# A change to a kernel

A Trainium2 kernel in raw Bass. Each change is traced through the code before it is run; then its result is given, and at the end why.

## The inputs

From the reference program:

~~~python
D_MODEL = 1024
BATCH = 1
SEQ = 512
DEPTH = 1
HEAD_DIM = 64
BRANCH_W = D_MODEL // 4
N_BRANCH = 4
N_HEADS = BRANCH_W // HEAD_DIM
SC_K = 3
SB_BLOCK = 128
SSM_GROUPS = 2
SSM_STATE = 64
SSM_CONV_K = 4
SSM_CHUNK = 256
SSM_CONV_DIM = BRANCH_W + 2 * SSM_GROUPS * SSM_STATE
MOBA_BLOCK = 256
MOBA_TOPK = 3
MOBA_QCHUNK = 128
SEQ_MULTIPLE = 256
FFN_HIDDEN = ((8 * D_MODEL + 3 * 256 - 1) // (3 * 256)) * 256
RMS_EPS = 1e-6
W_A_IN = 3 * BRANCH_W
W_B_IN = 3 * BRANCH_W
W_C_IN = BRANCH_W + SSM_CONV_DIM + N_HEADS
W_D_IN = 3 * BRANCH_W
W_G_IN = N_BRANCH * D_MODEL
IN_SPLITS = [W_A_IN, W_A_IN + W_B_IN, W_A_IN + W_B_IN + W_C_IN,
             W_A_IN + W_B_IN + W_C_IN + W_D_IN]
N_IN = W_A_IN + W_B_IN + W_C_IN + W_D_IN + W_G_IN
CHUNK = 64
EPS = 1e-6
ATT_HEADS = 16
ATT_KV_HEADS = 2
ATT_GROUP = ATT_HEADS // ATT_KV_HEADS
ATT_WIDTH = ATT_HEADS * HEAD_DIM
KV_WIDTH = ATT_KV_HEADS * HEAD_DIM
WINDOW = 128
WINDOW_CHUNKS = WINDOW // CHUNK
ROPE_THETA = 500000.0
def setup_inputs(seed=0):
    out = dict(first_inputs(seed))
    for name, value in second_inputs(seed + 1).items():
        if name != "x":
            out[name + "_2"] = value
    return out
def setup_inputs(seed=0):
    import zlib
    import numpy as np
    out = dict(_drawn_inputs(seed))
    spreads = {}
    factors = {'ssm_conv_b': 4.486,
     'ssm_norm_g': 6.155,
     'norm2_g': 4.616,
     'final_g': 2.75,
     'norm_g_2': 3.039,
     'b_merge_2': 24.563,
     'att_sinks_2': 64.0,
     'sg_b_2': 2.889,
     'sg_ln_g_2': 8.0,
     'sg_ln_b_2': 28.96}
    for name, (base, spread) in spreads.items():
        noise = np.random.default_rng([zlib.crc32(name.encode()), seed]).standard_normal(out[name].shape)
        drawn = base * np.exp(spread * noise) if base else spread * noise
        out[name] = __import__('jax').numpy.asarray(drawn.astype(out[name].dtype))
    for name, factor in factors.items():
        out[name] = (out[name] * factor).astype(out[name].dtype)
    return out
~~~

## The kernel

This version passes the check below. Parts that the changes do not touch are left out, as marked.

~~~python
import numpy as np
import concourse.bass as bass
from concourse import mybir
from contextlib import ExitStack
SEQ, DM = 512, 1024
P = 128
KD = DM // P
TT = SEQ // P
HEADS, DH = 4, 64
BW = HEADS * DH
FFN = 2816
FT = FFN // P
# ... lines 13 to 15 left out
UC = 256
# ... lines 17 to 40 left out
def build_program(nc, x, par, cst1, cst2a, w_in, w_branch, w_o, w_gu, w_down, w_in2, sg_w, sg_b, ln_g,
# ... lines 42 to 47 left out
    with ctx:
# ... lines 49 to 52 left out
        def sem(name):
            if name not in sems:
                sems[name] = ctx.enter_context(nc.semaphore(name))
            return sems[name]
        raw = place("raw", [P, 2, 8, UC], 0)
        whi = place("whi", [P, 2, 8, UC], 16, f32r)
        wlo = place("wlo", [P, 2, 8, UC], 32, f32r)
# ... lines 60 to 62 left out
        xT = place("xT", [P, KD, SEQ], 60)
        hh = place("hh", [P, KD, SEQ], 76, f32r)
        hl = place("hl", [P, KD, SEQ], 92, f32r)
# ... lines 66 to 124 left out
        r1 = place("r1", [P, SEQ], Z0 + 44)
        r2 = place("r2", [P, SEQ], Z0 + 46)
        cs2 = place("cs2", [P, 2, SEQ], 48)
        lng = place("lng", [P, DM], 52)
        lnb = place("lnb", [P, DM], 56)
        ath = place("ath", [P, KD, SEQ], Z0, f32r)
        atl = place("atl", [P, KD, SEQ], Z0 + 16, f32r)
# ... lines 132 to 134 left out
        rope_q = place("rope_q", [P, 2, SEQ], Z0 + 32)
        rope_t = place("rope_t", [P, 2, SEQ], Z0 + 36)
        rope_s = place("rope_s", [P, 2, SEQ], Z0 + 40)
        za_e = place("za_e", [P, 2, SEQ], Z0 + 12)
        y2 = place("y2", [P, KD, SEQ], Z0 + 48)
        q2 = place("q2", [P, 4, SEQ], Z0 + 48)
# ... lines 141 to 146 left out
        att_t = place("att_t", [P, SEQ], Z0 + 80)
# ... lines 148 to 173 left out
        def pcol(name, i, n=1):
            return prm[:, PAR[name][0] + i:PAR[name][0] + i + n]
# ... lines 176 to 197 left out
        half_c = sml[:, 232:252]
        less_sink = sml[:, 132:148]
        one_of_32 = sml[:, 252:256]
        G = [ctx.enter_context(nc.psum_tensor(f"gemm{i}", [P, 512], f32)) for i in range(2)]
        gemm23 = ctx.enter_context(nc.psum_tensor("gemm23", [P, 1024], f32))
# ... lines 203 to 209 stand in the diff
            return (mix01, gemm23)[s % 2][:, 448 + 4 * i:448 + 4 * i + 2]
        def w_from(s):
            return 64 if s % TT == 0 else 0
        def za_tile(m):
            return za[:, m % 4, :] if m < 6 else za_last[:, m - 6, :]
        def as_f32(ap):
            return ap.bitcast(f32)
# ... lines 217 to 241 left out
        n_ga = n_vs + 4
        n_uz = n_ga + 8
# ... lines 244 to 246 left out
        def tiles_before(n):
            return 2 * n + 2 * min(max(n - n_b0, 0), N_B)
        def bank_of(T):
            return G[T % 2] if tiles_before(n_qz + 2) <= T < tiles_before(n_ga + 1) else G[T % 4]
# ... lines 251 to 258 left out
        def _(sp):
# ... lines 260 to 294 left out
            def swap_rows(q, k):
                for half, whole in ((qs, q), (ks, k)):
                    for to in (0, 64):
                        sp.dma_start(half[to:to + 64, :, :], whole[64 - to:P - to, :, :]).then_inc(sem("swapped"), 16)
# ... lines 299 to 306 left out
                        sp.wait_ge(sem("tile_free"), tiles_before(8))
# ... lines 308 to 310 left out
                        sp.wait_ge(sem("tile_free"), tiles_before(11))
# ... lines 312 to 316 left out
            sp.dma_start(cs2[:, :, :], cst2a.rearrange("p (a s) -> p a s", a=2)).then_inc(sem("c2_in"), 16)
# ... lines 318 to 321 left out
            for n0, part, h0 in ffn_units:
                stream(n0, part, lambda u, slot: [(cols(w_gu, (u + h0) * P + c, P), raw[:, slot, :, at:at + P])
                                                  for c, at in ((0, 0), (FFN, P))])
                half = part // 2
# ... lines 326 to 339 left out
            def swap_rotary(p):
                sp.wait_ge(sem("tile_free"), tiles_before(n_qz + 2 * p) + 2)
                for r in (0, 64):
                    for a, b in ((0, 8), (8, 0)):
                        sp.dma_start(rope_t[r + a:r + a + 8, :, :], rope_s[r + b:r + b + 8, :, :]).then_inc(sem("rope_in"), 16)
            for p in range(4):
                for j, c0 in enumerate((I2_Q, I2_ZA)):
# ... lines 347 to 349 left out
                    if p == 0 and j == 1:
                        sp.wait_ge(sem("tile_free"), tiles_before(n_e0) + 1)
                        for r in (0, 64):
                            for a, b in ((0, 8), (8, 0)):
                                for kv in range(2):
                                    sp.dma_start(rope_t[r + a:r + a + 8, kv, :], rope_s[64 * kv + b:64 * kv + b + 8, 0, :])\
                                        .then_inc(sem("rope_in"), 16)
# ... lines 357 to 377 left out
        def _(pool):
            def rest(n, s, with_b=False):
# ... lines 380 to 383 left out
                for j in range(2):
                    for k in (0, 4):
                        a = lambda t: t[:, s, k:k + 4, j * P:(j + 1) * P]
                        last = nc.gpsimd.tensor_tensor(a(wlo), a(raw), as_f32(a(whi)), ALU.subtract)
# ... lines 388 to 395 left out
            for j in range(2):
# ... lines 397 to 400 left out
                for k in (0, 4):
                    a = lambda t: t[:, 0, k:k + 4, j * P:(j + 1) * P]
                    last = nc.gpsimd.tensor_tensor(a(wlo), a(raw), as_f32(a(whi)), ALU.subtract)
# ... lines 404 to 410 left out
        for h in range(HEADS):
            for slots, st in (((25 + 2 * h, 26 + 2 * h, 27 + 2 * h), "mo"), ((34 + 3 * h, 36 + 3 * h, 37 + 3 * h), "st")):
                for i, at in enumerate(slots):
                    step = (f"{st}{i + 1}", h)
                    if i == 2:
                        MIX.setdefault(at, []).insert(0, step)
                    else:
                        MIX.setdefault(at, []).append(step)
        def run_mix(stages, slot):
            for name, *args in MIX.get(slot, []):
                stages[name](*args)
# ... lines 422 to 428 stand in the diff
                    pe.wait_ge(sem("tile_free"), free_before(T) if isinstance(T, int) else Tv - 3)
                else:
# ... lines 431 to 449 stand in the diff
                pe.wait_ge(sem("tile_free"), free_before(T))
                pe.wait_ge(sem("hi_done"), n + 1)
                pe.wait_ge(sem("lo_done"), 2 * n + 2)
                for i in range(per_bank):
                    t = i if per_bank == TT else (T % 2) * per_bank + i
                    o = bank[:, i * w_cols:(i + 1) * w_cols]
                    for k in range(KD):
                        w, tok = slice(c0, c0 + w_cols), slice(t * P, (t + 1) * P)
                        mm(o, hh[:, k, tok], whi[:, s, k, w], start=(k == 0), stop=False)
                        mm(o, hl[:, k, tok], whi[:, s, k, w], start=False, stop=False)
                        last = mm(o, hh[:, k, tok], wlo[:, s, k, w], start=False, stop=(k == KD - 1))
                    if i == per_bank - 1:
# ... lines 462 to 470 stand in the diff
            def turn_in(m):
                pe.wait_ge(sem(f"x_in{m // 2}"), 16)
                for t in range(TT):
                    last = nc.tensor.transpose((G + M)[m][:, t * P:(t + 1) * P], xtm[:, t, m * P:(m + 1) * P], ident)
                last.then_inc(sem("xT_ps"), 1)
            def first_tile():
# ... lines 477 to 483 left out
                for k in range(KD):
# ... lines 485 to 490 left out
                    if k == KD - 1:
                        pe.wait_ge(sem("lo_done"), 1)
                        for i in range(KD - 1):
                            mm(bank[:, :], wlo[:, 0, i, 0:P], hh[:, i, :], start=False, stop=False)
                    pe.wait_ge(sem("h_lo"), k + 1)
                    mm(bank[:, :], whi[:, 0, k, 0:P], hh[:, k, :], start=(k == 0), stop=False)
                    mm(bank[:, :], whi[:, 0, k, 0:P], hl[:, k, :], start=False, stop=False)
                mm(bank[:, :], wlo[:, 0, KD - 1, 0:P], hh[:, KD - 1, :], start=False, stop=True).then_inc(sem("tile_done"), 1)
            def st_dt():
                pe.wait_ge(sem("wdt"), 1)
                for k in range(KD):
                    o = M[0][32 * (k % 4):32 * (k % 4) + 32, :]
                    last = mm(o, wdt[:, k, :], xT[:, k, :], start=(k < 4), stop=(k >= 4), tile_position=(0, 32 * (k % 4)))
# ... lines 504 to 564 left out
                    pe.wait_ge(sem("tile_free"), tiles_before(9))
# ... lines 566 to 601 left out
                    pe.wait_ge(sem("tile_free"), tiles_before(12))
# ... lines 603 to 634 left out
            for n in range(N_A):
                def after(j, n=n):
# ... lines 637 to 698 left out
                pe.wait_ge(sem("tile_free"), tiles_before(n_e0) + 2)
# ... lines 700 to 702 left out
            pos = [0]
            def keys_of(c):
                return (1,) if c == 0 else (0, 1)
            def w_scores(s):
                m, c = s // TT, s % TT
                if s % 8 == 0:
                    pe.wait_ge(sem("q_ready"), s // 8 + 1)
                if s == 0:
                    pe.wait_ge(sem("k_ready"), 1)
                if s == 1:
                    pe.wait_ge(sem("tile_free"), tiles_before(n_qz + 2))
                if s >= 2:
                    pe.wait_ge(sem("w_p"), s - 1)
                kv = m // 4
                for i in range(2):
                    n = 2 * c + i
                    k0 = max(n - 2, 0)
                    lo = 64 * (k0 + 2 - n)
                    for h in range(2):
                        r = slice(64 * h, 64 * h + 64)
                        last = mm(w_bank(s)[64 * i:64 * i + 64, h, lo:192], q2[r, m % 4, n * 64:n * 64 + 64],
                                  k2[r, kv, k0 * 64:n * 64 + 64], start=True, stop=True)
                last.then_inc(sem("w_ps"), 1)
            def w_turn(s):
                m, c = s // TT, s % TT
                pe.wait_ge(sem("w_p"), s + 1)
                if s >= 1:
                    pe.wait_ge(sem("w_pt"), s)
                for h in range(2):
                    for kb_ in keys_of(c):
                        last = nc.tensor.transpose(M[2][:, (2 * h + kb_) * P:(2 * h + kb_ + 1) * P],
                                                   wp[:, s % 3, h, kb_ * P:(kb_ + 1) * P], ident)
                last.then_inc(sem("w_t"), 1)
            def w_values(s):
                m, c = s // TT, s % TT
                pe.wait_ge(sem("w_pt"), s + 1)
                if c == 0 and m >= 1:
                    pe.wait_ge(sem("w_o"), m)
                kv = m // 4
                for h in range(2):
                    for kb_ in keys_of(c):
                        last = mm(M[3][64 * h:64 * h + 64, c * P:(c + 1) * P], v2[:, c - 1 + kb_, kv * DH:(kv + 1) * DH],
# ... lines 745 to 783 stand in the diff
                unit_fm(n_uz + 2 * p)
                if p == 0:
                    pe.wait_ge(sem("vb_ready"), TT)
                    pe.wait_ge(sem("wT_copied"), 2)
# ... lines 788 to 795 left out
                unit_fm(n_uz + 2 * p + 1)
            unit_fm(n_gs)
            unit_fm(n_gs + 1, sgh, sgl, ready=("sg_lo", 0))
# ... lines 799 to 806 left out
            for p in range(4):
                unit_fm(n_o2 + p, y2h, y2l, ready=None if p else ("y2_lo", 0),
                        after=lambda j: turn_out(2 * p + j - 1) if 2 * p + j else None)
# ... lines 810 to 815 left out
        def _(act):
            fn = nc.scalar.activation
            def split(n, i=0):
# ... lines 819 to 827 left out
                fn(a(whi), a(raw), ACT.Copy).then_inc(sem("hi_done"), 1)
# ... lines 829 to 842 left out
            for m in range(KD):
                if m == 2:
                    act.wait_ge(sem("first_raw"), 16)
                    fn(whi[:, 0, :, 0:P], raw[:, 0, :, 0:P], ACT.Copy).then_inc(sem("first_hi"), 1)
                act.wait_ge(sem("xT_ps"), m + 1)
                fn(hh[:, m, :], (G + M)[m][:, :], ACT.Copy, scale=pcol("g1", m)).then_inc(sem("h_hi"), 1)
            act.wait_ge(sem("raw_in0"), 16)
            fn(whi[:, 0, :, P:], raw[:, 0, :, P:], ACT.Copy).then_inc(sem("hi_done"), 1)
            for m in range(4, KD):
                act.wait_ge(sem("h_lo"), m + 1)
                fn(xT[:, m, :], M[m - 4][:, :], ACT.Copy).then_inc(sem("x_kept"), 1)
# ... lines 854 to 860 left out
            fn(ealog, pcol("alog", 0, 4), ACT.Exp).then_inc(sem("ealog"), 1)
            act.preload_act_table_set(EXP_TANH)
            act.wait_ge(sem("c1_in"), 16)
            fn(tri[:, 0:P], t_after, ACT.Copy).then_inc(sem("rounded_consts"), 1)
            fn(tri[:, P:], ones, ACT.Copy).then_inc(sem("rounded_consts"), 1)
# ... lines 866 to 878 left out
            def st_mn(g):
# ... lines 880 to 884 left out
                fn(yh[1][:, g, :], sz[:, g, :], ACT.Copy).then_inc(sem("yc_hi"), 1)
# ... lines 886 to 894 left out
            def st_mo2(h):
# ... lines 896 to 898 left out
                for b, c, a, w in (RUNS[0], RUNS[2]):
                    fn(mpt[:, a:a + w], M[b][:, c:c + w], ACT.Copy).then_inc(sem("mo_pt"), 1)
# ... lines 901 to 910 left out
            def st_st1(h):
# ... lines 912 to 926 left out
                fn(st_h[:, :], stsp[:, :], ACT.Copy).then_inc(sem("st_hi"), 1)
# ... lines 928 to 940 left out
            for n in range(N_A):
                for j in range(2):
# ... lines 943 to 949 left out
                            act.wait_ge(sem("tile_free"), tiles_before(5) + i - 3)
# ... lines 951 to 955 left out
                    if n == 2 and j == 1:
                        for f in range(2):
                            act.wait_ge(sem("ya"), f + 1)
                            fn(yh[0][:, f, :], xa[:, f, :], ACT.Copy).then_inc(sem("ya_hi"), 1)
                        fn(upper_r[:, :], upper, ACT.Copy).then_inc(sem("rounded_consts"), 1)
                    run_mix(stages, 2 * n + j)
            for i in range(N_B):
                n = n_b0 + i
                for j in range(2):
# ... lines 965 to 967 left out
                    act.wait_ge(sem("tile_free"), tiles_before(n) + 2 * j + 1)
                    sigmoid(gt[:, t % 2, :], gt[:, t % 2, :], 0.5).then_inc(sem("gate"), 1)
                    if i // 4 == 3:
                        m = t - 24
                        act.wait_ge(sem("m_sum"), m + 1)
                        fn(mh[:, m, :], merged[:, m, :], ACT.Copy, scale=0.5).then_inc(sem("m_hi"), 1)
                    run_mix(stages, 24 + t)
            for p in range(4):
                for j in range(2):
# ... lines 977 to 979 left out
                    act.wait_ge(sem("tile_free"), tiles_before(n_c0) + m + 1)
                    if m >= 2:
                        act.wait_ge(sem("acc0"), m - 1)
                    fn(hh[:, m, :], xT[:, m, :], ACT.Copy, scale=pcol("g2", m)).then_inc(sem("h2_hi"), 1)
                    fn(sq0[:, m % 2, :], xT[:, m, :], ACT.Square).then_inc(sem("sq0"), 1)
# ... lines 985 to 987 left out
            for f, (n0, part, h0) in enumerate(ffn_units):
# ... lines 989 to 992 left out
                        act.wait_ge(sem("tile_free"), 4 * i + tiles_before(n) + 1)
# ... lines 994 to 999 left out
                for m in range(KD):
# ... lines 1001 to 1003 left out
                    act.wait_ge(sem("tile_free"), tiles_before(n) + m % 2 + 1)
                    if m >= 2:
                        act.wait_ge(sem("acc2"), m - 1)
                    fn(hh[:, m, :], xT[:, m, :], ACT.Copy, scale=fgng[:, m:m + 1]).then_inc(sem("h3_hi"), 1)
                    fn(sq1[:, m % 2, :], xT[:, m, :], ACT.Square)
                    fn(sq2[:, m % 2, :], xT[:, m, :], ACT.Square, scale=pcol("fg", m)).then_inc(sem("sq12"), 1)
# ... lines 1010 to 1012 left out
            link(fn(r1[:, :], M[0][:, :], ACT.Ln, scale=1.0 / DM, bias=pcol("eps", 0)))
            fn(r2[:, :], r1[:, :], ACT.Exp, scale=-1.0).then_inc(sem("rms12"), 1)
            act.wait_ge(sem("rms12"), 1)
            fn(r1[:, :], r1[:, :], ACT.Exp, scale=-0.5).then_inc(sem("rms12"), 1)
# ... lines 1017 to 1019 left out
            pos = [0]
            def w_exp(s):
                act.wait_ge(sem("w_nm"), s + 1)
                b, m = 2 * (s % 3), s // TT
                for h in range(2):
                    p = w_bank(s)[:, h, w_from(s):]
                    fn(p, p, ACT.Exp, bias=wnm[:, b + h:b + h + 1], accum_out=wls[:, b + h:b + h + 1])
                for h in range(2):
                    last = fn(w_cols(s, 1)[:, h:h + 1], pcol("sink", 2 * m + h), ACT.Exp, bias=wnm[:, b + h:b + h + 1])
                last.then_inc(sem("w_e"), 1)
            def w_turned(s):
                act.wait_ge(sem("w_t"), s + 1)
                if s >= 2:
                    act.wait_ge(sem("w_v"), s - 1)
                if s % TT == 0:
                    for h in range(2):
                        last = fn(wpt[:, s % 2, (2 * h + 1) * P:(2 * h + 2) * P], M[2][:, (2 * h + 1) * P:(2 * h + 2) * P], ACT.Copy)
# ... lines 1037 to 1057 stand in the diff
                if m >= 2:
                    act.wait_ge(sem("za"), m - 1)
# ... lines 1060 to 1072 stand in the diff
                            attention_gate(2 * p - 1)
# ... lines 1074 to 1085 stand in the diff
            act.wait_ge(sem("ln_var"), 1)
            fn(lrs, lrs, ACT.Sqrt).then_inc(sem("ln_rs"), 1)
            def gates(n0, buf, i0, bias0):
                for p in range(4):
                    for u in range(2):
                        if n0 != n_ga or p + u > 0:
                            split(n0 + 2 * p + u + 1)
                        if u == 0:
                            for j in range(2):
                                m = 2 * p + j
                                act.wait_ge(sem("tile_free"), tiles_before(n0 + 2 * p) + j + 1)
                                fn(buf[:, j, :], buf[:, j, :], ACT.Sigmoid, bias=pcol("bm", bias0 + m)).then_inc(sem("gm_act"), 1)
                        elif i0:
                            for j in range(2):
                                m = 2 * p + j
                                act.wait_ge(sem("y2_sum"), m + 1)
                                fn(y2h[:, m, :], y2[:, m, :], ACT.Copy).then_inc(sem("y2_hi"), 1)
            gates(n_ga, g2t, 0, 0)
            for p in range(4):
# ... lines 1105 to 1107 left out
                    act.wait_ge(sem("tile_free"), tiles_before(n) + j + 1)
# ... lines 1109 to 1111 left out
                    act.wait_ge(sem("tile_free"), tiles_before(n + 1) + j + 1)
                    fn(zb[:, j, :], zb[:, j, :], ACT.Silu).then_inc(sem("zs_act"), 1)
                for j in range(2):
                    m = 2 * p + j
                    act.wait_ge(sem("sg"), m + 1)
                    fn(sgh[:, m, :], sgt[:, j, :], ACT.Copy).then_inc(sem("sg_hi"), 1)
            gates(n_gs, g4t, 1, 8)
            act.preload_act_table_set(EXP_LN)
            def copy_out(m):
                act.wait_ge(sem("o_ps"), m + 1)
                fn(ot[:, :, m * P:(m + 1) * P], M[1 + m % 3][:, :].rearrange("p (t c) -> p t c", t=TT), ACT.Copy)\
                    .then_inc(sem("o_copied"), 1)
            for p in range(4):
                split(n_o2 + p + 1)
                for j in range(2):
                    m = 2 * p + j
                    act.wait_ge(sem("tile_free"), tiles_before(n_o2) + m + 1)
                    if m >= 2:
                        act.wait_ge(sem("acc3"), m - 1)
                    fn(sq3[:, m % 2, :], xT[:, m, :], ACT.Square).then_inc(sem("sq3"), 1)
# ... lines 1132 to 1138 left out
            fn(ot[:, 1, :], ot[:, 1, :], ACT.Copy, scale=rcol[:, 1:2]).then_inc(sem("out_act"), 1)
        @block.vector
        def _(dve):
            v = nc.vector
            tt, ts, stt = v.tensor_tensor, v.tensor_scalar, v.scalar_tensor_tensor
# ... lines 1144 to 1148 left out
            def tile_ready(T):
                dve.wait_ge(sem("tile_done"), T + 1)
            def scaled(T, dst, scale=None):
                tile_ready(T)
                if scale is None:
                    ins = tt(dst, bank_of(T)[:, :], R[:, :], ALU.mult)
                else:
                    ins = stt(out=dst, in0=bank_of(T)[:, :], scalar=scale, in1=R[:, :], op0=ALU.mult, op1=ALU.mult)
                ins.then_inc(sem("tile_free"), 1)
                dve.wait_ge(sem("tile_free"), T + 1)
# ... lines 1159 to 1162 left out
                last.then_inc(sem("tile_free"), 1)
            v.memset(warm, 0.0).then_inc(sem("warm"), 1)
            dve.wait_ge(sem("start_in"), 32)
            for m in range(KD):
                dve.wait_ge(sem("h_hi"), m + 1)
                stt(out=hl[:, m, :], in0=(G + M)[m][:, :], scalar=pcol("g1", m), in1=as_f32(hh[:, m, :]),
                    op0=ALU.mult, op1=ALU.subtract).then_inc(sem("h_lo"), 1)
                for g in {0: (0,), 1: (1,), KD - 1: (2, 3)}.get(m, ()):
                    v.tensor_copy(xT[:, g, :], G[g][:, :]).then_inc(sem("xg_kept"), 1)
# ... lines 1172 to 1193 left out
            def silu_out(i, dst, val):
                dve.wait_ge(sem("sig"), i + 1)
                stt(out=dst, in0=etmp[:, :], scalar=1.0, in1=val, op0=ALU.add, op1=ALU.mult).then_inc(sem("silu"), 1)
# ... lines 1197 to 1231 left out
            def spread(h):
# ... lines 1233 to 1238 left out
                tt(adtb_l[:, :, :], wide, as_f32(adtb[:, :, :]), ALU.subtract).then_inc(sem("adtb"), 1)
# ... lines 1240 to 1283 left out
            def st_mn(g):
# ... lines 1285 to 1288 left out
                tt(yl[1][:, g, :], sz[:, g, :], as_f32(yh[1][:, g, :]), ALU.subtract).then_inc(sem("yc_lo"), 1)
# ... lines 1290 to 1318 left out
            def st_st1(h):
# ... lines 1320 to 1329 left out
                tt(st_l[:, :], stsp[:, :], as_f32(st_h[:, :]), ALU.subtract).then_inc(sem("st_lo"), 1)
# ... lines 1331 to 1345 left out
            for n in range(N_A):
                for j in range(2):
# ... lines 1348 to 1352 left out
                    elif n == 2:
                        scaled(T, cbuf[:, j, 2:])
                        if j == 1:
                            for f in range(2):
                                conv_a(f)
                            for f in range(2):
                                dve.wait_ge(sem("ya_hi"), f + 1)
                                tt(yl[0][:, f, :], xa[:, f, :], as_f32(yh[0][:, f, :]), ALU.subtract).then_inc(sem("ya_lo"), 1)
# ... lines 1361 to 1378 left out
            for i in range(N_B):
                n, br = n_b0 + i, i // 4
                for j in range(2):
# ... lines 1382 to 1384 left out
                    tt(g, G[T % 4][:, :], R[:, :], ALU.mult).then_inc(sem("tile_free"), 1)
# ... lines 1386 to 1389 left out
                            .then_inc(sem("tile_free"), 1)
                    else:
                        stt(out=g, in0=g, scalar=1.0, in1=G[(T + 1) % 4][:, :], op0=ALU.add, op1=ALU.mult)\
                            .then_inc(sem("tile_free"), 1)
                        dve.wait_ge(sem("tile_free"), T + 2)
                        last = tt(merged[:, m, :], merged[:, m, :], g, ALU.add)
                        if br == 3:
                            last.then_inc(sem("m_sum"), 1)
                            for mm_ in ([m - 1] if m else []) + ([m] if m == KD - 1 else []):
                                dve.wait_ge(sem("m_hi"), mm_ + 1)
                                stt(out=ml[:, mm_, :], in0=merged[:, mm_, :], scalar=0.5, in1=as_f32(mh[:, mm_, :]),
                                    op0=ALU.mult, op1=ALU.subtract).then_inc(sem("m_lo"), 1)
# ... lines 1402 to 1404 left out
            def accumulate(acc, sq, m, name):
                if m == 0:
                    v.tensor_copy(acc[:, :], sq[:, 0, :]).then_inc(sem(name), 1)
                else:
                    dve.wait_ge(sem(name), m)
                    tt(acc[:, :], acc[:, :], sq[:, m % 2, :], ALU.add).then_inc(sem(name), 1)
            def add_residual(T, m):
                tile_ready(T)
                tt(xT[:, m, :], xT[:, m, :], G[T % 4][:, :], ALU.add).then_inc(sem("tile_free"), 1)
            for m in range(KD):
                add_residual(tiles_before(n_c0) + m, m)
                dve.wait_ge(sem("h2_hi"), m + 1)
                stt(out=hl[:, m, :], in0=xT[:, m, :], scalar=pcol("g2", m), in1=as_f32(hh[:, m, :]),
                    op0=ALU.mult, op1=ALU.subtract).then_inc(sem("h2_lo"), 1)
# ... lines 1419 to 1421 left out
            def hidden_pair(i, n0, h0, before):
                for j in range(2):
# ... lines 1424 to 1427 left out
                    tt(fg_t[:, s, :], G[T % 4][:, :], R[:, :], ALU.mult).then_inc(sem("tile_free"), 1)
                    dve.wait_ge(sem("tile_done"), 4 * i + T + 2)
                    tt(fu_t[:, s, :], G[(T + 1) % 4][:, :], R[:, :], ALU.mult).then_inc(sem("tile_free"), 1)
                    dve.wait_ge(sem("tile_free"), 4 * i + T + 2)
# ... lines 1432 to 1436 left out
                    tt(flat(al), fu_t[:, s, :], as_f32(flat(ah)), ALU.subtract).then_inc(sem("act_lo"), 1)
            for f, (n0, part, h0) in enumerate(ffn_units):
# ... lines 1439 to 1442 left out
                if f < len(FFN_PARTS) - 1:
                    with dve.Fori(0, 2) as i:
                        for q in range(4):
                            tile = xT[:, bass.ds(4 * i + q, 1), :].rearrange("p a s -> p (a s)")
                            dve.wait_ge(sem("tile_done"), 4 * i + T0 + q + 1)
                            tt(tile, tile, G[(T0 + q) % 4][:, :], ALU.add).then_inc(sem("tile_free"), 1)
                    dve.wait_ge(sem("tile_free"), T0 + KD)
                    continue
                for m in range(KD):
                    add_residual(T0 + m, m)
                    dve.wait_ge(sem("h3_hi"), m + 1)
                    stt(out=hl[:, m, :], in0=xT[:, m, :], scalar=fgng[:, m:m + 1], in1=as_f32(hh[:, m, :]),
                        op0=ALU.mult, op1=ALU.subtract).then_inc(sem("h3_lo"), 1)
# ... lines 1456 to 1463 left out
            tt(R[:, :], r1[:, :], r2[:, :], ALU.mult).then_inc(sem("R3"), 1)
# ... lines 1465 to 1477 left out
            last.then_inc(sem("tile_free"), 1)
            tile_ready(T + 1)
            tt(wpt[:, 0, :], G[(T + 1) % 4][:, :], R[:, :], ALU.mult).then_inc(sem("tile_free"), 1)
# ... lines 1481 to 1490 left out
            link(ts(less_sink, pcol("sink", 0, 16), -1.0, None, ALU.mult))
            def finish_keys():
                dve.wait_ge(sem("rope_in"), 128)
                dve.wait_ge(sem("tile_free"), tiles_before(n_e0) + 1)
                tt(k2[:, :, :], k2[:, :, :], rope_t[:, :, :], ALU.add)
                dve.wait_ge(sem("v2_ps"), 1)
                last = v.tensor_copy(v2[:, :, :].rearrange("p t c -> p (t c)"), M[2][:, :])
                last.then_inc(sem("k_ready"), 1)
                dve.wait_ge(sem("k_ready"), 1)
            pos = [0]
            def w_soft(s):
                b, m = 2 * (s % 3), s // TT
                dve.wait_ge(sem("w_ps"), s + 1)
                if s % TT == 0:
                    link(v.memset(w_bank(s)[0:64, :, 64:P], NEG))
                link(v.reduce_max(w_cols(s, 0), w_bank(s)[:, :, w_from(s):], AX.X))
                stt(out=wnm[:, b:b + 2], in0=w_cols(s, 0), scalar=-1.0, in1=less_sink[:, 2 * m:2 * m + 2],
                    op0=ALU.mult, op1=ALU.min).then_inc(sem("w_nm"), 1)
            def w_norm(s):
                b, sl, lo = 2 * (s % 3), s % 3, w_from(s)
                dve.wait_ge(sem("w_e"), s + 1)
                link(tt(w_cols(s, 2), w_cols(s, 1), wls[:, b:b + 2], ALU.add))
                link(v.reciprocal(wls[:, b:b + 2], w_cols(s, 2)))
                if s >= 3:
                    dve.wait_ge(sem("w_t"), s - 2)
                for i in range(2):
                    r = slice(64 * i, 64 * i + 64)
# ... lines 1518 to 1545 stand in the diff
                    dve.wait_ge(sem("za_e"), m + 1)
                    stt(out=za_tile(m), in0=za_e[:, m % 2, :], scalar=1.0, in1=za_tile(m), op0=ALU.add, op1=ALU.mult)\
                        .then_inc(sem("za"), 1)
# ... lines 1549 to 1588 stand in the diff
                        last = ts(vg[:, t, p * UC:(p + 1) * UC], bank_of(T)[:, i * UC:(i + 1) * UC], rcol[:, t:t + 1], None, ALU.mult)
                    last.then_inc(sem("tile_free"), 1)
# ... lines 1591 to 1598 stand in the diff
                    for half in range(2):
                        last = v.bn_stats(bns[:, (2 * t + half) * 6:(2 * t + half + 1) * 6], vg[:, t, half * 512:(half + 1) * 512])
                link(last)
                for t in range(TT):
                    last = v.bn_aggr(mv[:, 2 * t:2 * t + 2], bns[:, 12 * t:12 * t + 12])
                link(last)
                link(ts(lrs, mv.rearrange("p (t a) -> p t a", a=2)[:, :, 1], EPS, None, ALU.add))
                v.reciprocal(lrs, lrs).then_inc(sem("ln_var"), 1)
                dve.wait_ge(sem("ln_rs"), 1)
            def layer_norm(t):
                link(ts(vg[:, t, :], vg[:, t, :], mv[:, 2 * t:2 * t + 1], lrs[:, t:t + 1], ALU.subtract, ALU.mult))
                link(tt(vg[:, t, :], vg[:, t, :], lng[:, :], ALU.mult))
                tt(vg[:, t, :], vg[:, t, :], lnb[:, :], ALU.add).then_inc(sem("vb_ready"), 1)
            def gates(n0, buf, second):
                for p in range(4):
                    n = n0 + 2 * p
                    for j in range(2):
                        scaled(tiles_before(n) + j, buf[:, j, :])
# ... lines 1617 to 1620 left out
                    for j in range(2):
                        m, T = 2 * p + j, tiles_before(n + 1) + j
                        dve.wait_ge(sem("gm_act"), m + 1 + (KD if second else 0))
                        tile_ready(T)
                        if not second:
                            tt(y2[:, m, :], G[T % 4][:, :], buf[:, j, :], ALU.mult).then_inc(sem("tile_free"), 1)
                            dve.wait_ge(sem("tile_free"), T + 1)
                        else:
                            tt(buf[:, j, :], G[T % 4][:, :], buf[:, j, :], ALU.mult).then_inc(sem("tile_free"), 1)
                            dve.wait_ge(sem("tile_free"), T + 1)
                            tt(y2[:, m, :], y2[:, m, :], buf[:, j, :], ALU.add).then_inc(sem("y2_sum"), 1)
                            dve.wait_ge(sem("y2_hi"), m + 1)
                            tt(y2l[:, m, :], y2[:, m, :], as_f32(y2h[:, m, :]), ALU.subtract).then_inc(sem("y2_lo"), 1)
            gates(n_ga, g2t, False)
            for p in range(4):
# ... lines 1636 to 1640 left out
                for j in range(2):
# ... lines 1642 to 1653 left out
                    tt(sgl[:, m, :], d, as_f32(sgh[:, m, :]), ALU.subtract).then_inc(sem("sg_lo"), 1)
            gates(n_gs, g4t, True)
            for m in range(KD):
                T = tiles_before(n_o2) + m
                add_residual(T, m)
                dve.wait_ge(sem("tile_free"), T + 1)
                if m >= 2:
                    dve.wait_ge(sem("o_ps"), m - 1)
                ts(fo[:, m % 2, :], xT[:, m, :], pcol("fg2", m), None, ALU.mult).then_inc(sem("fo"), 1)
# ... lines 1663 to 1668 left out
def constants():
# ... lines 1670 to 1675 left out
    half = 8
# ... lines 1677 to 1683 left out
def kernel(x, norm1_g, w_in, conv_a_w, ssm_conv_w, ssm_conv_b, ssm_dt_bias, ssm_a_log, ssm_d, ssm_norm_g, w_branch,
# ... lines 1685 to 1688 left out
    col = lambda a: np.asarray(a).reshape(-1, P).T
# ... lines 1690 to 1692 left out
        np.repeat(np.asarray(ssm_d).reshape(2, 2).T, 64, axis=0), col(norm2_g), col(final_g), col(norm_g_2), col(b_merge_2),
        col(final_g_2), row(att_sinks_2), row(ssm_dt_bias), row(ssm_a_log),
        np.full((P, 1), EPS, np.float32)], axis=1))
# ... lines 1696 to 1710 left out
~~~

## The check

Each version is built for the chip and then run in the instruction-level simulator with its race detector on. The run must end, and the outputs must be finite and agree with the reference within bounds. A version can fail by a data race, a semaphore race, a deadlock, NaN or inf, wrong values, a read of memory that it has not written, or a refusal by the build. The simulator fills memory that was never written with NaN and refuses most reads of bytes that still belong to an earlier tile.

## Change 1, to the kernel above

~~~diff
--- before.py
+++ after.py
@@ -203,7 +203,9 @@
         G = G + [gemm23[:, 0:512], gemm23[:, 512:1024]]
         mix01 = ctx.enter_context(nc.psum_tensor("mix01", [P, 1024], f32))
         M = [mix01[:, 0:512], mix01[:, 512:1024]] + [ctx.enter_context(nc.psum_tensor(f"mix{i}", [P, 512], f32)) for i in (2, 3)]
-        STEPS, W_PER = KD * TT, 6
+        STEPS = KD * TT
+        W_AT = ((12,), (4, 20), (12,), (4, 20))
+        W_END = STEPS + 5
         def w_bank(s):
             return (mix01, gemm23)[s % 2][:, :].rearrange("p (h c) -> p h c", h=2)[:, :, 0:192]
         def w_cols(s, i):
@@ -422,7 +424,7 @@
         @block.tensor
         def _(pe):
             mm = nc.tensor.matmul
-            def gemm_fm(T, n, s, xh, xl, kts, col, first, whi_=whi, wlo_=wlo, hook=None, ready=None):
+            def gemm_fm(T, n, s, xh, xl, kts, col, first, whi_=whi, wlo_=wlo, hooks=None, ready=None):
                 bank = bank_of(T) if isinstance(T, int) else G[T[1]]
                 Tv = T if isinstance(T, int) else T[0]
                 if not isinstance(T, int) or T >= 4:
@@ -431,19 +433,20 @@
                     pe.wait_ge(sem("xg_kept"), T + 1)
                 if first:
                     pe.wait_ge(sem("hi_done"), n + 1)
-                half = (3 * kts // 2 + 1) // 2
                 for k in range(kts):
                     if ready:
                         pe.wait_ge(sem(ready[0]), ready[1] + k + 1)
                     w = whi_[:, s, k, col:col + P]
                     mm(bank[:, :], w, xh[:, k, :], start=(k == 0), stop=False)
                     mm(bank[:, :], w, xl[:, k, :], start=False, stop=False)
-                    if hook and k == half - 1:
-                        hook()
+                    if hooks and 2 * k + 2 in hooks:
+                        hooks[2 * k + 2]()
                 if whi_ is whi:
                     pe.wait_ge(sem("lo_done"), 2 * n + 1 + col // P)
                 for k in range(kts):
                     last = mm(bank[:, :], wlo_[:, s, k, col:col + P], xh[:, k, :], start=False, stop=(k == kts - 1))
+                    if hooks and 2 * kts + k + 1 in hooks:
+                        hooks[2 * kts + k + 1]()
                 last.then_inc(sem("tile_done"), 1)
             def gemm_tm(T, n, c0, w_cols, per_bank, hook=None):
                 bank, s = bank_of(T), n % 2
@@ -462,9 +465,9 @@
                         last.then_inc(sem("tile_done"), 1)
                     if hook:
                         hook()
-            def unit_fm(n, xh=hh, xl=hl, kts=KD, after=None, hook=None, ready=None):
-                for j in range(2):
-                    gemm_fm(tiles_before(n) + j, n, n % 2, xh, xl, kts, j * P, j == 0, hook=hook,
+            def unit_fm(n, xh=hh, xl=hl, kts=KD, after=None, hooks=None, ready=None):
+                for j in range(2):
+                    gemm_fm(tiles_before(n) + j, n, n % 2, xh, xl, kts, j * P, j == 0, hooks=None if j else hooks,
                             ready=None if j else ready)
                     if after:
                         after(j)
@@ -745,39 +748,37 @@
                                   wpt[:, s % 2, (2 * h + kb_) * P:(2 * h + kb_ + 1) * P],
                                   start=(kb_ == keys_of(c)[0]), stop=(kb_ == 1))
                 last.then_inc(sem("w_v"), 1)
-            def w_slot(limit):
+            def w_slot():
                 i = pos[0]
-                if i >= limit and limit < STEPS:
-                    return
-                if i < STEPS:
-                    w_scores(i)
-                if 0 <= i - 4 < STEPS:
-                    w_values(i - 4)
-                if 0 <= i - 3 < STEPS:
-                    w_turn(i - 3)
+                if i % 2 == 0:
+                    for s in (i, i + 1):
+                        if s < STEPS:
+                            w_scores(s)
+                    for s in (i - 4, i - 3):
+                        if 0 <= s < STEPS:
+                            w_values(s)
+                if 0 <= i - 2 < STEPS:
+                    w_turn(i - 2)
                 pos[0] += 1
             for p in range(4):
                 n = n_qz + 2 * p
-                lim = W_PER * p
                 for u in range(2):
                     for j in range(2):
                         gemm_fm(tiles_before(n + u) + j, n + u, (n + u) % 2, hh, hl, KD, j * P, j == 0,
-                                hook=lambda: w_slot(lim))
+                                hooks={at: w_slot for at in W_AT[2 * u + j]} if p else None)
                         if p == 0 and u == 0:
                             (turn_rows, turn_keys)[j]()
-                        if j == 0:
-                            w_slot(lim)
             for p in range(4):
                 n = n_vs + p
                 for j in range(2):
-                    gemm_tm(tiles_before(n) + j, n, 0, UC, 2, hook=lambda: w_slot(STEPS))
+                    gemm_tm(tiles_before(n) + j, n, 0, UC, 2, hook=w_slot)
             def pairs_after_first(n0, xh, xl):
                 with pe.Fori(1, 4) as p:
                     for u, (h, l) in enumerate(((hh, hl), (xh, xl))):
                         for j in range(2):
                             T = tiles_before(n0 + u) + j
                             gemm_fm((4 * p + T, T % 4), 2 * p + n0 + u, (n0 + u) % 2, h, l, KD, j * P, j == 0)
-            unit_fm(n_ga, hook=lambda: w_slot(STEPS), after=lambda j: w_slot(STEPS))
+            unit_fm(n_ga, hooks={4: w_slot})
             unit_fm(n_ga + 1, ath, atl, ready=("at_lo", 0))
             pairs_after_first(n_ga, ath, atl)
             for p in range(4):
@@ -1037,21 +1038,19 @@
                 else:
                     last = fn(wpt[:, s % 2, :], M[2][:, :], ACT.Copy)
                 last.then_inc(sem("w_pt"), 1)
-            def w_out(s):
-                if s % TT == TT - 1:
-                    m = s // TT
-                    act.wait_ge(sem("w_o"), m + 1)
-                    fn(ath[:, m, :], att_t[:, :], ACT.Copy).then_inc(sem("at_hi"), 1)
-            def w_slot(limit):
+            def w_out(m):
+                act.wait_ge(sem("w_o"), m + 1)
+                fn(ath[:, m, :], att_t[:, :], ACT.Copy).then_inc(sem("at_hi"), 1)
+            def w_slot():
                 i = pos[0]
-                if i >= limit and limit < STEPS:
-                    return
-                if 0 <= i - 3 < STEPS:
-                    w_turned(i - 3)
-                if i < STEPS:
-                    w_exp(i)
-                if 0 <= i - 4 < STEPS:
-                    w_out(i - 4)
+                if i % 2 == 0:
+                    for s in (i, i + 1):
+                        if s < STEPS:
+                            w_exp(s)
+                if 0 <= i - 2 < STEPS:
+                    w_turned(i - 2)
+                if i % TT == 3 and i >= 7:
+                    w_out((i - 7) // TT)
                 pos[0] += 1
             def attention_gate(m):
                 act.wait_ge(sem("tile_free"), tiles_before(n_qz + m // 2 * 2 + 1) + m % 2 + 1)
@@ -1060,13 +1059,12 @@
                 sigmoid(za_e[:, m % 2, :], za_tile(m)).then_inc(sem("za_e"), 1)
             for p in range(4):
                 n = n_qz + 2 * p
-                lim = W_PER * p
                 for u in range(2):
                     for j in range(2):
-                        w_slot(lim)
+                        for _ in W_AT[2 * u + j] if p else ():
+                            w_slot()
                         if j == 0:
                             split(n + u + 1)
-                            w_slot(lim)
                         if u == 1 and j == 1:
                             attention_gate(2 * p)
                         if u == 0 and j == 0 and p >= 1:
@@ -1074,12 +1072,12 @@
             for p in range(4):
                 split(n_vs + p + 1)
                 for i in range(4):
-                    w_slot(STEPS)
+                    w_slot()
                     if i == 1 and p == 0:
                         attention_gate(KD - 1)
             split(n_ga + 1)
-            while pos[0] < STEPS + 5:
-                w_slot(STEPS)
+            while pos[0] < W_END:
+                w_slot()
             for t in range(TT):
                 act.wait_ge(sem("tile_free"), tiles_before(n_vs + 4))
                 fn(vg[:, t, :], vg[:, t, :], ACT.Gelu).then_inc(sem("vs_act"), 1)
@@ -1518,28 +1516,28 @@
                     last = tt(wp[r, sl, :, 64 * i + lo:64 * i + 192], w_bank(s)[r, :, lo:],
                               wls[r, b:b + 2].unsqueeze(2).broadcast_to((64, 2, 192 - lo)), ALU.mult)
                 last.then_inc(sem("w_p"), 1)
-            def w_out(s):
-                if s % TT == TT - 1:
-                    m = s // TT
-                    dve.wait_ge(sem("w_v"), s + 1)
-                    tt(att_t[:, :], M[3][:, :], za_tile(m), ALU.mult).then_inc(sem("w_o"), 1)
-            def w_rest(s):
-                if s % TT == TT - 1:
-                    m = s // TT
-                    dve.wait_ge(sem("at_hi"), m + 1)
-                    tt(atl[:, m, :], att_t[:, :], as_f32(ath[:, m, :]), ALU.subtract).then_inc(sem("at_lo"), 1)
-            def w_slot(limit):
+            def w_out(m):
+                dve.wait_ge(sem("w_v"), TT * (m + 1))
+                tt(att_t[:, :], M[3][:, :], za_tile(m), ALU.mult).then_inc(sem("w_o"), 1)
+            def w_rest(m):
+                dve.wait_ge(sem("at_hi"), m + 1)
+                tt(atl[:, m, :], att_t[:, :], as_f32(ath[:, m, :]), ALU.subtract).then_inc(sem("at_lo"), 1)
+            def w_slot(between=None):
                 i = pos[0]
-                if i >= limit and limit < STEPS:
-                    return
-                if i < STEPS:
-                    w_soft(i)
-                if 0 <= i - 1 < STEPS:
-                    w_norm(i - 1)
-                if 0 <= i - 5 < STEPS:
-                    w_rest(i - 5)
-                if 0 <= i - 4 < STEPS:
-                    w_out(i - 4)
+                if i % 2 == 0:
+                    for s in (i, i + 1):
+                        if s < STEPS:
+                            w_soft(s)
+                if between:
+                    between()
+                if i % 2 == 0:
+                    for s in (i, i + 1):
+                        if s < STEPS:
+                            w_norm(s)
+                if i % TT == 3 and i >= 7:
+                    w_out((i - 7) // TT)
+                if i % TT == 0 and i >= 8:
+                    w_rest((i - 8) // TT)
                 pos[0] += 1
             def gate_attention(p):
                 for m in (2 * p, 2 * p + 1):
@@ -1549,40 +1547,54 @@
                 dve.wait_ge(sem("za"), 2 * p + 2)
             for p in range(4):
                 n = n_qz + 2 * p
-                lim = W_PER * p
-                for u in range(2):
+                def take_q(j):
+                    T = tiles_before(n) + j
+                    tile_ready(T)
+                    tt(rope_s[:, j, :], bank_of(T)[:, :], cs2[:, 1, :], ALU.mult)
+                    tt(rope_q[:, j, :], bank_of(T)[:, :], cs2[:, 0, :], ALU.mult).then_inc(sem("tile_free"), 1)
+                def finish_q():
+                    dve.wait_ge(sem("rope_in"), 128 + 64 * (p + 1))
+                    b = 2 * p % 4
+                    tt(q2[:, b:b + 2, :], rope_q[:, :, :], rope_t[:, :, :], ALU.add).then_inc(sem("q_ready"), 1)
+                    dve.wait_ge(sem("q_ready"), p + 1)
+                def take_za(j):
+                    m, T = 2 * p + j, tiles_before(n + 1) + j
+                    tile_ready(T)
+                    if 4 <= m < 6:
+                        dve.wait_ge(sem("w_o"), m - 3)
+                    scaled(T, za_tile(m), 0.5)
+                def scale_x(j):
+                    m = 2 * p + j
+                    stt(out=xT[:, m, :], in0=xT[:, m, :], scalar=pcol("fg", m), in1=r1[:, :], op0=ALU.mult, op1=ALU.mult)\
+                        .then_inc(sem("x_scaled"), 1)
+                if p == 0:
+                    tile_ready(tiles_before(n))
+                    finish_keys()
+                    take_q(0)
+                    take_q(1)
+                    finish_q()
                     for j in range(2):
-                        m, T = 2 * p + j, tiles_before(n + u) + j
-                        w_slot(lim)
-                        if j == 0:
-                            w_slot(lim)
-                        if u == 1 and j == 0:
-                            dve.wait_ge(sem("rope_in"), 128 + 64 * (p + 1))
-                            b = 2 * p % 4
-                            tt(q2[:, b:b + 2, :], rope_q[:, :, :], rope_t[:, :, :], ALU.add).then_inc(sem("q_ready"), 1)
-                            dve.wait_ge(sem("q_ready"), p + 1)
-                        tile_ready(T)
-                        if u == 0:
-                            if p == 0 and j == 0:
-                                finish_keys()
-                            tt(rope_s[:, j, :], bank_of(T)[:, :], cs2[:, 1, :], ALU.mult)
-                            tt(rope_q[:, j, :], bank_of(T)[:, :], cs2[:, 0, :], ALU.mult).then_inc(sem("tile_free"), 1)
-                        else:
-                            if 4 <= m < 6:
-                                dve.wait_ge(sem("w_o"), m - 3)
-                            scaled(T, za_tile(m), 0.5)
-                        if p >= 1 and u == 0 and j == 1:
-                            gate_attention(p - 1)
-                        if u == 1:
-                            stt(out=xT[:, m, :], in0=xT[:, m, :], scalar=pcol("fg", m), in1=r1[:, :], op0=ALU.mult, op1=ALU.mult)\
-                                .then_inc(sem("x_scaled"), 1)
+                        take_za(j)
+                        scale_x(j)
+                    continue
+                w_slot()
+                take_q(0)
+                w_slot()
+                w_slot(lambda: take_q(1))
+                gate_attention(p - 1)
+                finish_q()
+                w_slot()
+                take_za(0)
+                w_slot(lambda: scale_x(0))
+                w_slot()
+                take_za(1)
+                scale_x(1)
             dve.wait_ge(sem("x_scaled"), KD)
             for p in range(4):
                 n = n_vs + p
                 for j in range(2):
                     T = tiles_before(n) + j
-                    w_slot(STEPS)
-                    w_slot(STEPS)
+                    w_slot()
                     tile_ready(T)
                     for i in range(2):
                         t = (T % 2) * 2 + i
@@ -1591,8 +1603,9 @@
                     dve.wait_ge(sem("tile_free"), T + 1)
                     if p == 0 and j == 1:
                         gate_attention(3)
-            while pos[0] < STEPS + 5:
-                w_slot(STEPS)
+                    w_slot()
+            while pos[0] < W_END:
+                w_slot()
             def layer_norm_stats():
                 for t in range(TT):
                     dve.wait_ge(sem("vs_act"), t + 1)
~~~

### Trace

1. The hunks, in order.
- `W_PER` gives way to `W_AT` (six slots per p) and `W_END = 37`.
- `gemm_fm`, `unit_fm`: `hooks` keyed by matmul count replace `hook`.
- PE `w_slot`: even i issues scores (i, i+1) and values (i-4, i-3); every i issues turn(i-2). Touches mix01, gemm23, M[2], M[3].
- ACT `w_slot`: exp (i, i+1) at even i, turned(i-2), out at i%4==3.
- DVE `w_slot`: soft and norm in pairs, out at i%4==3, rest at i%4==0; the body of the p loop is written out by hand; one slot moves after the tile in the n_vs loop.

2. Slot counts. PE: keys 4, 12 are met by `2 * k + 2`, key 20 by `2 * kts + k + 1` at k=3. p=1..3 give 18 slots (0..17), `gemm_tm` gives 2 per tile × 8 = 16 (18..33), `unit_fm(n_ga, hooks={4: w_slot})` gives slot 34. turn(31) is at slot 33; values(30, 31) at slot 34. All 32 steps are issued. ACT and DVE run to slot 36: out(7) at 35, rest(7) at 36. Counts agree.

3. Does gemm23 collide with gemm tiles? scores(1) now sits in slot 0, inside tile T=tiles_before(n_qz+2); it waits `tile_free >= tiles_before(n_qz + 2)`, all p=0 tiles, which DVE frees with no slot in between. `bank_of` uses `G[T % 2]` until `tiles_before(n_ga + 1)`. The last gemm23 reader is norm(31) at DVE slot 30; turn(31) waits `w_p >= 32` on PE before unit n_ga+1. Closed.

4. Waits in slot i (even), for deadlock. PE scores(i+1) waits `w_p >= i`: norm(i-1), DVE slot i-2. DVE norm(i+1) waits `w_t >= i-1`: turn(i-2), PE slot i, issued after scores and values of that slot. values(i-3) waits `w_pt >= i-2`: turned(i-3), ACT slot i-1, after turn(i-3), PE slot i-1. turn(i-2) waits `w_pt >= i-2`, the same. ACT exp(i+1) waits `w_nm`, soft precedes norm on DVE. turned(i-2) waits `w_v >= i-3`, values(i-4), PE slot i. turned(i-1) at slot i+1 waits `w_v >= i-2`, values(i-3), slot i. values(4m) at slot 4m+4 waits `w_o >= m`: out(m-1) at DVE slot 4m+3, which waits `w_v >= 4m`, values(4m-1) at PE slot 4m+2. Every edge points backward.

5. `wp[:, s % 3]`: norm(s) waits turn(s-3); turn(s) waits `w_p >= s + 1`. For s=3, norm at slot 2 waits `w_t >= 1`, turn(0) at PE slot 2. Ordered.

6. `wnm`, `wls`, index `2 * (s % 3)`: soft(s) waits `w_ps >= s+1`; scores(s) waited norm(s-2), which waited exp(s-2), later on ACT than exp(s-3). exp(s) writing wls follows norm(s-2) by that chain, hence norm(s-3) in DVE order. The semaphore chain holds.

7. PSUM banks with two steps in flight. Steps i and i+1 use mix01 and gemm23, disjoint. `w_cols(s, i)` lies at columns 448.. of the first bank of the same tensor: soft(s), exp(s), norm(s) chain by `w_nm`, `w_e`, `w_p`. M[2]: turn(s) waits `w_pt >= s`. M[3]: out(m) waits `w_v >= 4(m+1)`, next values wait `w_o`. A hook mid-group starts groups only in other banks. No collision.

8. q_ready. scores(8) at slot 8 (p=2, first slot of tile u=0, j=1; p=2 covers 6..11) needs `q_ready >= 2`, given in p=1. scores(16) at slot 16 (p=3) needs 3, given in p=2. scores(24) needs 4, given in p=3. q2 overwrite: p=2 `finish_q` writes q2[:, 0:2], read by scores 0..7. DVE reaches it after slot 8, whose soft(9) waited `w_ps >= 10`. p=3 writes 2:4, read by scores 8..15; DVE slot 14 soft(15) waited `w_ps >= 16`. Both exact enough and closed.

9. DVE against tiles, p=1. Slot 0 (PE in tile q0), take_q(0), slot 1 (empty), slot 2 (PE at key 20 of q1): soft, take_q(1) waits tile q1 done. PE slot 2: scores(2,3) need `w_p >= 2` (DVE slot 0), turn(0). No cycle. `finish_q` waits `rope_in`, which SP issues after `tile_free`; the SP order around `swap_rotary` is left out. In the old code the same wait also preceded take_za(0), now one slot earlier, so it asks SP nothing more of PE.

10. gate_attention(p-1) waits `za_e`: ACT gates 2p-2 in the previous p and 2p-1 after its slot 6(p-1), earlier than DVE's position. ACT `attention_gate(2 * p)` comes after its slots 4, 5 of that p and waits take_za(0), which DVE does after slot 3. It waits `za >= m-1`, given in p. Fine.

11. za_tile reuse. take_za for m=4 (p=2, after slot 9) waits `w_o >= 1`: out(0) at slot 7. m=5 (after slot 11) waits `w_o >= 2`: out(1) at slot 11, issued just before. Met. out(m) needs za gated: out(0) at 7, gated in p=1; out(2) at 15, gated in p=2; out(4) at 23, gated in p=3; out(6) at 31, gated in the n_vs loop p=0. `dve.wait_ge(sem("za"), 2 * p + 2)` orders it.

12. att_t. DVE out(m) at 4m+7, ACT copy waits `w_o`, DVE rest(m) at 4m+8 reads att_t and increments `at_lo`, out(m+1) rewrites att_t at 4m+11. ACT's read is covered by `at_hi`. Is DVE's read ordered before DVE's write? Slot 4m+8 holds norm before rest; slot 4m+10 has `link` waits in soft and norm, on later DVE instructions of the FIFO queue, between the two.

13. Aliases. `ath` at Z0..Z0+16, `za_e` at Z0+12..Z0+16 is ath[6:8]. ACT out(6) is at slot 31; za_e's last reader is gate_attention(3) at DVE near slot 20, before DVE out(6). `y2` over `q2` is written after all scores. The places of `za`, `wp`, `wpt` are left out.

14. rope buffers. take_q(0) in p writes rope_q after finish_q(p-1) waited `q_ready`; rope_s after `rope_in`. For p=0 `finish_keys` precedes, as before. swap(p) writing rope_t waits take_q(1) of p, after finish_q(p-1). Closed.

15. n_vs loop. Tile T holds PE slots a, a+1; in the second, `tile_done` precedes the hook. DVE: slot a, tile, slot a+1. Slot 18 norm(19) needs turn(16), PE slot 18. ACT `attention_gate(7)` after ACT slot 19 waits take_za(1) of p=3; DVE gate_attention(3) comes after slot 20. ACT slot 19 out(3) waits DVE slot 19. No cycle. ACT `split` positions: split(n_vs+p+1) precedes slots 18+4p.., its waits are left out. PE slot 34 values(30,31), DVE 35 out(7), ACT 35, DVE 36; `at_lo` feeds unit n_ga+1. The n_ga tiles wait on DVE freeing n_vs tiles before slot 33; tile n_ga j=0 needs `hi_done` from `split(n_ga)`, issued before ACT slot 30.

16. Forecast. Counts, banks and waits close on the printed lines. The riskiest new accesses are the q2 overwrite in p=3, closed by `dve.wait_ge(sem("w_ps"), s + 1)` at s=15, and take_za for m=5, closed by out(1) in slot 11. The check is expected to pass; residual risk lies in the unprinted `split` and SP waits.

Verdict before the run: it passes the check (chance of passing: 77 in 100).

### Result

The version passed the check. It also gave the right result on a Trainium2 chip.

## Why change 1 passed

A near version deadlocked:

~~~text
DeadlockException: Deadlock detected!
simulate(): machine quiescent with 34 timeline(s) still parked — deadlock:
  core 0 I-5095: parked on SemWait { wait: SyncWait { sync_type: semaphore, id: 187, ant_name: Some("w_o"), wait_mode: sem_ge_imm, wait_value: Some(2), wait_reg: None }, receive_overhead_ns: 29 }
  core 0 I-665: parked on SemWait { wait: SyncWait { sync_type: semaphore, id: 111, ant_name: Some("tile_free"), wait_mode: sem_ge_imm, wait_value: Some(180), wait_reg: None }, receive_overhead_ns: 0 }
[cut]
~~~

From that version to this one:

~~~diff
--- before.py
+++ after.py
@@ -1587,6 +1587,6 @@
                 take_za(0)
                 w_slot(lambda: scale_x(0))
+                w_slot()
                 take_za(1)
-                w_slot()
                 scale_x(1)
             dve.wait_ge(sem("x_scaled"), KD)
~~~

The tightest place is `take_za(1)` at p=2, where m=5. Its tile `za[:, m % 4, :]` is `za[:, 1, :]`, still needed by `w_out(1)`, so it waits `dve.wait_ge(sem("w_o"), m - 3)`, a value of 2. The only increment of `w_o` is DVE's own `w_out`. It is issued when `i % TT == 3 and i >= 7`: out(0) at slot 7, out(1) at slot 11. p=2 runs slots 6 to 11, so slot 11 is the sixth `w_slot()`. This version issues that call just before `take_za(1)`, so the increment precedes the wait in DVE's instruction stream.

The near version issued it after `take_za(1)`. DVE then waited for an increment standing behind the wait. The message shows I-5095 parked on `w_o` with wait_value 2 and does not name its engine. ACT's `w_out(1)` at slot 11 and PE's `w_values(8)` at slot 12 also wait for `w_o >= 2`; all three waits need the same increment, which DVE never reaches. I-665 on `tile_free` 180 likely waits for tiles that the stalled DVE never frees.

The rule comes from the code: a wait cannot be met by a later instruction of the same engine. At p=1 and p=3, m lies outside `4 <= m < 6`. At p=2, m=4 needs only out(0). A chip hang of the near version: not run.

The trace in hindsight. Step 11 decided it: "m=5 (after slot 11) waits `w_o >= 2`: out(1) at slot 11, issued just before." The recount agrees, and step 16 named this access among the riskiest. Two steps have false details. Step 8 calls slot 8 the first slot of tile u=0, j=1; it is the second (key 20), and slot 7 is the first. Step 12 fails for m=6: slots 32 and 34 hold no soft or norm, since `s < STEPS` is false there. Between rest(6) at slot 32 and out(7) at slot 35 stands instead `dve.wait_ge(sem("tile_free"), T + 1)` of the last n_vs tile. Step 9 (SP order around `swap_rotary`), step 13 (places of `za`, `wp`, `wpt`) and step 15 (the waits inside `split`) rested on left-out lines. The passing run settles them for the check: no deadlock, race or stale read. The chip run gave the right result.

To carry over. When software-pipeline slots are moved relative to tile work in raw Bass, number the slots on each engine. For each wait on a semaphore that the same engine increments, here `w_o` before a reused `za` tile, check that the incrementing slot is issued before the wait.
